# A change to a kernel

A Trainium2 kernel in Tile. Each change is traced through the code before it is run; then its result is given, and at the end why.

## The inputs

From the reference program:

~~~python
D_MODEL = 1024
BATCH = 1
SEQ = 512
DEPTH = 1
HEAD_DIM = 64
SWA_Q_HEADS = 8
SWA_KV_HEADS = 2
SWA_GROUP = SWA_Q_HEADS // SWA_KV_HEADS
WINDOW = 128
DIFF_HEADS = 4
DIFF_V_DIM = 2 * HEAD_DIM
SWA_WIDTH = SWA_Q_HEADS * HEAD_DIM
DIFF_WIDTH = DIFF_HEADS * DIFF_V_DIM
MIX_WIDTH = SWA_WIDTH + DIFF_WIDTH
QA_COLS = SWA_Q_HEADS * HEAD_DIM
KA_COLS = SWA_KV_HEADS * HEAD_DIM
VA_COLS = SWA_KV_HEADS * HEAD_DIM
QB_COLS = DIFF_HEADS * 2 * HEAD_DIM
KB_COLS = DIFF_HEADS * 2 * HEAD_DIM
VB_COLS = DIFF_HEADS * DIFF_V_DIM
IN_COLS = QA_COLS + KA_COLS + VA_COLS + QB_COLS + KB_COLS + VB_COLS
IN_SPLITS = (QA_COLS, QA_COLS + KA_COLS, QA_COLS + KA_COLS + VA_COLS,
             QA_COLS + KA_COLS + VA_COLS + QB_COLS,
             QA_COLS + KA_COLS + VA_COLS + QB_COLS + KB_COLS)
Q_BLOCK = 128
D_FF = 4 * D_MODEL
CONV_WIDTH = 3
EPS = 1e-6
N_HEADS = 16
ATTN_WIDTH = N_HEADS * HEAD_DIM
KV_LATENT = 128
IDX_HEADS = 8
IDX_DIM = 64
TOPK_MAX = 256
RNN_WIDTH = 1024
def setup_inputs(seed=0):
    out = dict(first_inputs(seed))
    for name, value in second_inputs(seed + 1).items():
        if name != "x":
            out[name + "_2"] = value
    return out
def setup_inputs(seed=0):
    import zlib
    import numpy as np
    out = dict(_drawn_inputs(seed))
    spreads = {}
    factors = {'diff_lq1': 8.0,
     'conv_b': 2.714,
     'norm_gain_2': 6.655,
     'b_merge_2': 37.799,
     'kv_norm_gain_2': 8.0,
     'idx_ln_gain_2': 8.0,
     'idx_ln_bias_2': 8.0,
     'conv_b_2': 24.26,
     'b_rg_a_2': 64.0,
     'b_rg_x_2': 64.0,
     'final_norm_gain_2': 31.111}
    for name, (base, spread) in spreads.items():
        noise = np.random.default_rng([zlib.crc32(name.encode()), seed]).standard_normal(out[name].shape)
        drawn = base * np.exp(spread * noise) if base else spread * noise
        out[name] = __import__('jax').numpy.asarray(drawn.astype(out[name].dtype))
    for name, factor in factors.items():
        out[name] = (out[name] * factor).astype(out[name].dtype)
    return out
~~~

## The kernel

This version passes the check below. Parts that the changes do not touch are left out, as marked.

~~~python
import math
from contextlib import ExitStack
import numpy as np
import concourse.bacc as _bacc
import concourse.bass as bass
import concourse.tile as tile
from concourse import mybir
from concourse._compat import with_exitstack
from concourse.bass_utils import run_bass_kernel_spmd
F32 = mybir.dt.float32
F32R = mybir.dt.float32r
AF = mybir.ActivationFunctionType
OP = mybir.AluOpType
P = 128
S = 512
D = 1024
KT = D // P
BIG = 1e30
NEG = -3e38
EPS = 1e-6
LAMBDA_INIT = 0.8 - 0.6 * math.exp(-0.0)
NSLOT = 52
PRM = dict(q1=6, q2=2.8, qm=2.5, qe=0.7, la=6, lead=0.61, lt=-0.071, ll=0.08, lw=0.11, k7=8, tk='xr4', nw=3, nm=6, wb=0.37, xb=-0.84, pe=0.35, lp=-0.03, LT=0.2, LD=0.13, LA=0.14, LP=0.1)
NRAW = 3
NWT = 4
def _alibi(n):
    def pow2(m):
        start = 2.0 ** (-8.0 / m)
        return [start ** (i + 1) for i in range(m)]
    if math.log2(n).is_integer():
        s = pow2(n)
    else:
        c = 2 ** int(math.floor(math.log2(n)))
        s = pow2(c) + pow2(2 * c)[0::2][: n - c]
    return [float(v) for v in np.array(sorted(s, reverse=True), dtype=np.float32)]
SLOPES = _alibi(12)
SLOPES2 = [float(np.float32(2.0 ** (-8.0 * (h + 1) / 16))) for h in range(16)]
PERM_A = np.concatenate([np.r_[t * 64:(t + 1) * 64, (t + 4) * 64:(t + 5) * 64] for t in range(4)])
MRS = ((0, 1), (2, 3), (4,), (5, 6, 7))
ORD = ["kb0", "qb0", "kb1", "qb1", "vb0", "vb1", "kb2", "qb2", "kb3", "qb3", "vb2", "vb3"]
UNITS = (["ka", "qa0", "qa1", "qa2", "qa3", "va"]
         + ORD
         + [f"wo{f}" for f in range(8)])
NG = 4
for _g in range(NG):
    for _j in range(8):
        UNITS += [f"ug{_g * 8 + _j}", f"uv{_g * 8 + _j}"]
        if _j == 0 and _g >= 1:
            UNITS += [f"dn{_g - 1}_{f}" for f in range(8)]
UNITS += [f"dn{NG - 1}_{f}" for f in range(8)]
UNITS += ["ckv", "kw"] + [f"qi{t}" for t in range(4)]
for _f in range(0, 8, 2):
    UNITS += [f"xr{_f}", f"xr{_f + 1}", f"gr{_f}", f"gr{_f + 1}"]
# ... lines 54 to 61 left out
UIDX = {n: i for i, n in enumerate(UNITS)}
NU = len(UNITS)
VEC_SPEC = [("attn_pre", 8), ("swa_out", 4), ("subln", 1), ("attn_post", 8), ("ffn_pre", 8),
# ... lines 65 to 70 left out
VOFF = {}
# ... lines 72 to 75 left out
NV = _o
CON_SPEC = [("ident", 128), ("tab", 512), ("swa", 256), ("cmask", 128), ("cdup", 128)]
COFF = {}
# ... lines 79 to 82 left out
NCON = _o
def _unit_arrays(i):
# ... lines 85 to 87 left out
    def seg(w, base, f):
        return w[:, base + f * P: base + (f + 1) * P]
    qa = w_in[:, :512][:, PERM_A]
    w_out = np.concatenate([i["w_out"][0][:512][PERM_A], i["w_out"][0][512:]], axis=0)
    kw = np.zeros((D, P), np.float32)
    kw[:, :72] = w_in2[:, o2[3]:o2[3] + 72]
    w_up, w_dn = i["w_up"][0], i["w_down"][0]
    for name in UNITS:
# ... lines 96 to 99 left out
        elif name == "ckv":
            u = seg(w_in2, o2[1], 0)
        elif name == "kw":
            u = kw
        elif name[:2] == "vb":
            p, f = divmod(int(name[2:]), 2)
            u = w_in[f * 512:(f + 1) * 512, o1[5] + p * 256:o1[5] + (p + 1) * 256]
        elif name.startswith("dn"):
            g, f = map(int, name[2:].split("_"))
            u = w_dn[g * D:(g + 1) * D, f * P:(f + 1) * P]
        elif name[0] == "q" and name[1:].isdigit():
            u = seg(w_in2, o2[0], int(name[1:]))
        else:
# ... lines 113 to 124 left out
def _pack(i):
    i = {k: np.asarray(v) for k, v in i.items()}
    wpk = np.empty((NU, P, KT * P), np.float32)
    for n, u in enumerate(_unit_arrays(i)):
        wpk[n] = u.reshape(-1, P, u.shape[1]).transpose(1, 0, 2).reshape(P, KT * P)
    def cols(v):
        return np.asarray(v).reshape(-1, P).T
    def rep(v):
        return np.broadcast_to(np.asarray(v).reshape(1, -1), (P, np.asarray(v).size))
    parts = {"attn_pre": cols(i["attn_pre_g"]), "swa_out": cols(i["swa_out_g"][0][PERM_A]),
# ... lines 135 to 139 left out
             "kvg": cols(i["kv_norm_gain_2"]), "ilg": cols(np.tile(i["idx_ln_gain_2"][0], 2)),
             "ilb": cols(np.tile(i["idx_ln_bias_2"][0], 2)),
# ... lines 142 to 173 left out
    A = np.ascontiguousarray
    return {"xt": A(xt), "wpk": wpk, "vec": A(vec), "con": A(con), "wukv": A(wukv).reshape(P, 4, S), "wrg": A(wrg).reshape(P, 4, S)}
FULL = slice(0, S)
HALF = (slice(0, 256), slice(256, 512))
_END = object()
class _Eng:
    def __init__(self, b, key, eng):
        self.b, self.key, self.eng = b, key, eng
    def __getattr__(self, op):
        f, b, key = getattr(self.eng, op), self.b, self.key
        def call(*a, **k):
            r = f(*a, **k)
            b.account(key, op, a, k)
            return r
        return call
class _NC:
    def __init__(self, b, nc):
        for n, k in (("tensor", "T"), ("vector", "D"), ("scalar", "A"), ("gpsimd", "P"), ("sync", "S")):
            setattr(self, n, _Eng(b, k, getattr(nc, n)))
class _Gen:
    __slots__ = ("gen", "ready", "hint", "prio")
FAM = {AF.Exp: 0, AF.Sqrt: 3, AF.Gelu_apprx_tanh: 11, AF.Sigmoid: 2, AF.Silu: 18}
LAT = {}
class _Build:
    def __init__(self, tc, ctx, ins, out, dbg=None):
        self.tc, self.ins, self.out, self.dbg = tc, ins, out, dbg
        self.realnc = tc.nc
        self.nc = _NC(self, tc.nc)
        E = ctx.enter_context
        self.big = E(tc.tile_pool(name="big", bufs=1))
        self.wpool = E(tc.tile_pool(name="wpool", bufs=1))
        self.slots = E(tc.tile_pool(name="slots", bufs=1))
        self.pers = E(tc.tile_pool(name="pers", bufs=1))
        self.small = E(tc.tile_pool(name="small", bufs=1))
        self.psum = E(tc.tile_pool(name="psum", bufs=1, space=bass.MemoryType.PSUM))
        E(tc.manual_schedule())
        self.W, self.raw, self.hi = {}, {}, {}
        self.n_dma = self.n_hi = self.n_lo = 0
        self.live, self.la, self.cur, self.crit = 0, 3, 0, 0
        self.cnt = 0
        self.active, self.queues = [], []
        self.T = {}
        self.free = dict(T=0.0, D=0.5, A=0.6, P=0.6, S=-0.5)
        self.wf, self.rf = {}, {}
        self.fam = None
        self.rawrel, self.wrel = {}, [0.0] * NWT
        self.fin, self.issued = 0.0, 0
        LAT.update(T=PRM["LT"], D=PRM["LD"], A=PRM["LA"], P=PRM["LP"], S=3.2)
        self.psn = dict(mm=0, lg=0, pt=0, o=0)
        self.psrel = {k: [0.0, 0.0] for k in self.psn}
        self.mmt, self.nlg = ("mm",), 0
    def nm(self, name):
        self.cnt += 1
        return f"{name}_{self.cnt}"
    def slot(self, name, dt=F32):
        return self.slots.tile([P, S], dt, name=self.nm(name), tag="s", bufs=NSLOT)
    def sm(self, name, n):
        return self.small.tile([P, n], F32, name=self.nm(name), tag=f"sm{n}", bufs=16)
    def region(self, ap):
        d = ap.ap
        st = d[0][0]
        lo = ap.offset % st if st else 0
        w = 1
        for a, n in list(d)[1:]:
            w += a * (n - 1)
        if ap.name.startswith("ps_"):
            return ap.name, range(0, 1)
        return ap.name, range(lo // P, (lo + w - 1) // P + 1)
    def when(self, ap):
        n, r = self.region(ap)
        f = self.wf.get(n, {})
        return max(f.get(i, 0.0) for i in r)
    def account(self, key, op, args, kw):
        aps = [a for a in list(args) + list(kw.values()) if isinstance(a, bass.AP)]
        outs = [a for n, a in kw.items() if n in ("out", "accum_out") and isinstance(a, bass.AP)]
        if "out" not in kw:
            outs.append(args[0])
        oid = set(id(a) for a in outs)
        n = max(a.free_size() if callable(a.free_size) else a.free_size for a in aps)
        t = self.free[key]
        t00 = t
        for a in aps:
            nm, r = self.region(a)
            f = self.wf.get(nm)
            if f and not (key == "T" and id(a) in oid):
                t = max([t] + [f.get(i, 0.0) for i in r])
            if id(a) in oid:
                f = self.rf.get(nm)
                if f:
                    t = max([t] + [f.get(i, 0.0) for i in r])
        if key == "T":
            n = outs[0].free_size() if callable(outs[0].free_size) else outs[0].free_size
            m = args[1].free_size() if callable(args[1].free_size) else args[1].free_size
            if op == "transpose":
                c = 0.109
            elif args[1].dtype == F32R:
                c = max(n / 2400.0, 0.1) + 0.003
            elif m <= 64:
                c = max(n / 930.0, 0.08)
            else:
                c = max(4 * n / 2400.0, 0.21) + 0.004
        elif key == "D":
            c = 0.07 + n * 0.00104
            if op == "tensor_copy" and not any(a.name.startswith("ps_") for a in aps):
                c = 0.07 + n * 0.00052
            if op in ("tensor_tensor_scan", "scalar_tensor_tensor"):
                c += 0.06
            elif op == "tensor_scalar" and not any(a.name.startswith("ps_") for a in aps):
                c = 0.13 + n * 0.00052
        elif key == "A":
            c = 0.094 + n * 0.000833
            if any(a.name.startswith("ps_") for a in aps):
                c -= 0.042
            c += n * 0.000182 * sum(isinstance(kw.get(x), bass.AP) for x in ("scale", "bias"))
            if "accum_out" in kw:
                c += 0.093
            if op == "activation":
                f = args[2] if len(args) > 2 else kw["func"]
                if f == AF.Tanh:
                    f = self.fam if self.fam is not None and self.fam != 3 else 0
                else:
                    f = FAM.get(f)
                if f is not None and f != self.fam:
                    self.fam = f
                    c += 1.28
        elif key == "P":
            c = 0.15 + n * 0.0021
        else:
            c = n * P * 4 / 350000.0
        e = t + c
        self.free[key] = e
        for a in aps:
            nm, r = self.region(a)
            f = (self.wf if id(a) in oid else self.rf).setdefault(nm, {})
            for i in r:
                f[i] = max(f.get(i, 0.0), e + LAT[key])
        if key != "S":
            self.fin = max(self.fin, e + LAT[key])
        self.last = (t, e)
        self.issued += 1
    def vp(self, n, bias=0.0):
        now = self.free["T"]
        p = max(self.free["P"], now) + PRM["pe"] + bias
        return self.nc.gpsimd if p < max(self.free["D"], now) else self.nc.vector
    def ps(self, tag):
        assert self.psn[tag] < 2
        self.psn[tag] += 1
        t = self.psum.tile([P, S], F32, name=self.nm("ps_" + tag), tag=tag, bufs=2)
        q = self.psrel[tag]
        q.sort()
        self.wf[t.name] = {0: 0.0}
        self.rf[t.name] = {0: q.pop(0)}
        return t
    def rel(self, *ps):
        for p in ps:
            tag = p.name.split("_")[1]
            self.psn[tag] -= 1
            self.psrel[tag].append(max(self.rf[p.name].get(0, 0.0), self.wf[p.name].get(0, 0.0)))
    def psw(self, tag, n=1):
        while self.psn[tag] + n > 2 or sorted(self.psrel[tag])[n - 1] > self.free["T"] + PRM["lp"]:
            yield "T"
        if n == 1:
            return self.ps(tag)
        return [self.ps(tag) for _ in range(n)]
    def psm(self, tag):
        tags = self.mmt if tag == "mm" else (tag,)
        self.until(lambda: any(self.psn[t] < 2 for t in tags))
        tag = min((t for t in tags if self.psn[t] < 2), key=lambda t: min(self.psrel[t]))
        return self.ps(tag)
    def v(self, name, j=0):
        o, n = VOFF[name]
        return self.vec[:, o + j:o + j + 1]
    def vv(self, name):
        o, n = VOFF[name]
        return self.vec[:, o:o + n]
    def dump(self, name, ap):
        if self.dbg is not None:
            self.dbg(self.realnc, name, ap)
    def step(self, g):
        self.fin, n = 0.0, self.issued
        r = next(g.gen, _END)
        if r is _END:
            self.active.remove(g)
            return True
        g.hint = r
        g.ready = self.fin
        return self.issued > n
    def spawn(self, gen, prio=5, hint=None):
        g = _Gen()
        g.gen, g.ready, g.hint, g.prio = gen, 0.0, hint, prio
        self.active.append(g)
        self.active.sort(key=lambda x: x.prio)
    def new_queue(self, period):
        q = dict(items=[], period=period, at=0.0)
        self.queues.append(q)
        return q
    def ok(self, g):
        now, h, lead = self.free["T"], g.hint, PRM["lead"]
        if h is None:
            return g.ready <= now + lead
        if h == "T":
            return g.ready <= now + PRM["lt"]
        if h == "L":
            return self.cur >= UIDX[PRM["tk"]] and max(g.ready, self.free["D"]) <= now + PRM["ll"]
        if h == "E":
            d, p = max(self.free["D"], now), max(self.free["P"], now)
            return max(g.ready, p if p + PRM["pe"] < d else d) <= now + lead
        return max(g.ready, self.free[h]) <= now + lead
    def sched(self):
        for _ in range(4):
            some = False
            self.weights(True)
            for g in list(self.active):
                if self.ok(g) and self.step(g):
                    some = True
            for q in self.queues:
                while q["items"] and self.free["T"] >= q["at"] and q["items"][0][0]():
                    q["at"] = max(q["at"], self.free["T"] - q["period"]) + q["period"]
                    self.spawn(q["items"].pop(0)[1])
                    some = True
            self.weights(False)
            if not some:
                break
    def until(self, pred):
        n = 0
        while not pred():
            self.sched()
            if pred():
                break
            self.free["T"] += 0.2
            n += 1
            assert n < 3000, [(g.gen.__qualname__, g.gen.gi_frame.f_lineno, g.ready, g.hint) for g in self.active]
    def drain(self):
        self.until(lambda: not self.active and not any(q["items"] for q in self.queues))
    def dma_w(self, upto):
        while self.n_dma <= min(upto, NU - 1):
            i = self.n_dma
            r = self.wpool.tile([P, KT * P], F32, name=f"wr{i}", tag="wr", bufs=NRAW)
            if i >= NRAW:
                self.rf[r.name] = {j: self.rawrel[i - NRAW] for j in range(KT)}
            self.nc.sync.dma_start(r, self.ins["wpk"][i])
            self.raw[i] = r
            self.n_dma += 1
    def hi_w(self, upto):
        nc = self.nc
        while self.n_hi <= min(upto, NU - 1):
            i = self.n_hi
            self.dma_w(i)
            if self.live < NWT:
                self.live += 1
                h = self.wpool.tile([P, KT * P], F32R, name=f"wh{i}", tag="wh", bufs=NWT)
                if self.wrel:
                    self.rf[h.name] = dict.fromkeys(range(KT), self.wrel.pop(0))
                nc.scalar.activation(h, self.raw[i], AF.Copy)
                self.hi[i] = [h]
            else:
                self.hi[i] = [self.slot("sh", F32R), self.slot("sh", F32R)]
                for j, h in enumerate(self.hi[i]):
                    nc.scalar.activation(h, self.raw[i][:, j * S:(j + 1) * S], AF.Copy)
            self.n_hi += 1
    def lo_w(self, upto):
        nc = self.nc
        while self.n_lo <= min(upto, NU - 1):
            i = self.n_lo
            self.hi_w(i)
            hs, r = self.hi.pop(i), self.raw.pop(i)
            if len(hs) == 1:
                ls = [self.wpool.tile([P, KT * P], F32R, name=f"wl{i}", tag="wl", bufs=NWT)]
                self.vp(KT * P, PRM["wb"]).tensor_sub(ls[0], r, hs[0].bitcast(F32))
            else:
                ls = [self.slot("sl", F32R), self.slot("sl", F32R)]
                for j in range(2):
                    self.vp(S, PRM["wb"]).tensor_sub(ls[j], r[:, j * S:(j + 1) * S], hs[j].bitcast(F32))
            self.rawrel[i] = max(self.when(x) for x in ls)
            self.W[i] = (hs, ls)
            self.n_lo += 1
            self.dma_w(self.n_lo - 1 + NRAW)
    def weights(self, urgent):
        now = self.free["T"]
        if self.crit and not urgent:
            return
        tgt = min(self.cur + (1 if urgent else self.la), NU - 1)
        lead = PRM["lead"] if urgent else PRM["lw"]
        if self.n_lo < self.n_hi:
            i = self.n_lo
            if i <= tgt and max(self.when(self.hi[i][-1]),
                                  0.0 if urgent else min(self.free["D"], self.free["P"] + PRM["wb"])) <= now + lead:
                self.lo_w(i)
        if self.n_hi <= min(tgt, self.n_lo + 1) and self.n_hi < self.n_dma:
            i = self.n_hi
            if max(self.when(self.raw[i]), 0.0 if urgent else self.free["A"]) <= now + lead:
                self.hi_w(i)
    def drop_w(self, i):
        if len(self.W.pop(i)[0]) == 1:
            self.live -= 1
            self.wrel.append(self.free["T"])
    def mm3(self, ps, i, k, xs, sl, start, stop):
        nc = self.nc
        hs, ls = self.W[i]
        if len(hs) == 1:
            w = slice(k * P, (k + 1) * P)
            wh, wl = hs[0][:, w], ls[0][:, w]
        else:
            w = slice(k % 4 * P, (k % 4 + 1) * P)
            wh, wl = hs[k // 4][:, w], ls[k // 4][:, w]
        xh, xl = xs[k]
        nc.tensor.matmul(ps[:, sl], wh, xh[:, sl], start=start, stop=False)
        nc.tensor.matmul(ps[:, sl], wh, xl[:, sl], start=False, stop=False)
        nc.tensor.matmul(ps[:, sl], wl, xh[:, sl], start=False, stop=stop)
    def unit(self, name, xs, evac, tag="mm"):
        i = UIDX[name]
        self.cur = i
        ps = self.psm(tag)
        self.lo_w(i)
        for k in range(KT):
            self.mm3(ps, i, k, xs, FULL, k == 0, k == KT - 1)
            if k < KT - 1:
                self.sched()
        self.drop_w(i)
        self.spawn(evac(ps, FULL))
        self.sched()
    def group(self, names, xs, evacs, tags=("mm", "mm", "lg"), halves=None, outer="unit", ready=None, late=None,
              note=None):
        idx = [UIDX[n] for n in names]
        n = len(names)
        if halves is None:
            parts = [(FULL, tags)]
        else:
            parts = [(HALF[h], tags[n * h:n * h + n]) for h in range(2)]
        for pi, (sl, tg) in enumerate(parts):
            ps = [None] * n
            if isinstance(outer, list):
                order = outer
            elif outer == "unit":
# ... lines 508 to 514 left out
            for u, k in order:
                if ready is not None:
                    self.until(lambda: ready(u, k, sl))
                if idx[u] > self.cur:
                    self.cur = idx[u]
# ... lines 520 to 523 left out
                left[u] -= 1
                if note is not None and u == n - 1:
                    note["k"] = k
                if left[u] == 0:
                    if pi == len(parts) - 1:
                        self.drop_w(idx[u])
                    self.spawn(evacs[u](ps[u], sl))
                self.sched()
    def split(self, src, gain=None, name="x", dst=None, sl=FULL):
# ... lines 533 to 536 left out
        if gain is None:
            nc.scalar.activation(h[:, sl], src, AF.Copy)
            yield "E"
            self.vp(sl.stop - sl.start).tensor_sub(l[:, sl], src, h[:, sl].bitcast(F32))
        else:
            nc.scalar.activation(h[:, sl], src, AF.Identity, scale=gain)
# ... lines 543 to 545 left out
    def stack_q(self, src, scale=None):
        nc = self.nc
        A = [self.slot("sq0", F32R), self.slot("sq1", F32R)]
        R = (slice(0, 64), slice(64, 128))
# ... lines 550 to 563 left out
    def stack_k(self, src):
        nc = self.nc
        B = [self.slot("sk0", F32R), self.slot("sk1", F32R)]
        L = [self.slot("skl0", F32R), self.slot("skl1", F32R)]
        R = (slice(0, 64), slice(64, 128))
        for e in range(2):
            nc.gpsimd.memset(L[e][R[1 - e], :].bitcast(F32), 0.0)
        for e in range(2):
            yield "A"
# ... lines 573 to 580 left out
    def logits(self, pls, q, k, b, c0, c1, o=0):
        nc = self.nc
        if c1 - c0 < 256:
            c1 = c0 + 256
        w = slice(b * P, (b + 1) * P)
        for n, K in enumerate(k):
            for e in range(2):
                nc.tensor.matmul(pls[e][:, o:o + c1 - c0], q[e][:, w], K[e][:, c0:c1], start=n == 0, stop=n == 1)
    def new_xs(self):
        out = []
        for k in range(KT):
            out.append((self.big.tile([P, S], F32R, name=self.nm(f"xh{k}"), tag=f"xh{k}", bufs=1),
                        self.big.tile([P, S], F32R, name=self.nm(f"xl{k}"), tag=f"xl{k}", bufs=1)))
        return out
    def warm(self, func):
        w = self.sm("warm", 1)
        self.nc.scalar.activation(w, self.ones, func)
    def g_row(self, sq, scale, rb, sl=FULL, rows=P, post=1.0):
        nc = self.nc
        b0, b1 = sl.start // P, sl.stop // P
        n = b1 - b0
        sq = sq if isinstance(sq, list) else [sq]
        while max(self.when(q[:, sl]) for q in sq) > self.free["T"]:
            yield "T"
        ps = yield from self.psw("pt")
        for b in range(b0, b1):
            for j, q in enumerate(sq):
                for w in (0, 64):
                    nc.tensor.matmul(ps[w:w + 64, b - b0:b - b0 + 1], q[:rows, b * P + w:b * P + w + 64],
                                     self.ones[:rows, 0:1], start=(j == 0), stop=(j == len(sq) - 1))
        yield "D"
        u = self.sm("u", n)
# ... lines 613 to 638 left out
    def setup(self):
        nc, ins = self.nc, self.ins
        self.vec = self.pers.tile([P, NV], F32, name="vec")
        self.con = self.pers.tile([P, NCON], F32, name="con")
        self.vec0 = self.pers.tile([P, 8], F32, name="vec0")
        self.ones = self.pers.tile([P, 1], F32, name="ones")
        nc.vector.memset(self.ones, 1.0)
        self.xres = [self.big.tile([P, S], F32, name=f"xres{k}") for k in range(KT)]
# ... lines 647 to 653 left out
        for u in range(3):
            self.raw[u] = self.wpool.tile([P, KT * P], F32, name=f"wr{u}", tag="wr", bufs=NRAW)
        for n in ("x0", "v", "w00", "x1", "w10", "w20", "x2", "x3", "w01", "x4", "w11", "w21", "x5", "x6", "x7"):
            if n == "v":
                nc.sync.dma_start(self.vec0, ins["vec"][:, 0:8])
            elif n[0] == "x":
                nc.sync.dma_start(self.xres[int(n[1])], ins["xt"][:, int(n[1]), :])
            else:
                u, h = int(n[1]), int(n[2])
                nc.sync.dma_start(self.raw[u][:, h * S:(h + 1) * S], ins["wpk"][u, :, h * S:(h + 1) * S])
        self.n_dma = 3
        nc.sync.dma_start(self.con, ins["con"])
        nc.sync.dma_start(self.vec, ins["vec"])
        def c(n):
            o, w = COFF[n]
            return self.con[:, o:o + w]
        self.ident, self.tab, self.swa = c("ident"), c("tab"), c("swa")
        self.cmask, self.cdup = c("cmask"), c("cdup")
    def acc_sq(self, acc, src, sl, done=None, keep=8):
        nc = self.nc
        st = acc.setdefault(sl.start, dict(n=0, lst=[]))
        q = self.slot("sq")
        nc.scalar.activation(q[:, sl], src, AF.Square)
        n = st["n"]
        st["n"] += 1
        if not st["lst"] or n >= keep:
            st["lst"].append(q)
        else:
            yield "E"
            a = st["lst"][0][:, sl]
            while self.when(a) > self.free["T"] + PRM["lead"]:
                yield "E"
            self.vp(sl.stop - sl.start).tensor_add(a, a, q[:, sl])
        if done is not None:
            done[sl.start] += 1
    def start(self):
# ... lines 690 to 694 left out
        st = {"ok": [False] * KT, "r": False, "rt": self.pers.tile([P, 4], F32, name="rtok")}
        def one(k):
            while self.when(self.xres[k]) > self.free["T"] + PRM["lead"]:
                yield
            yield from self.split(self.xres[k], self.vec0[:, k:k + 1], dst=xs[k])
            st["ok"][k] = True
        def sqs():
            for k in range(KT):
                while not st["ok"][k]:
                    yield "A"
                self.spawn(self.acc_sq(acc, self.xres[k], FULL, done=dn), prio=3)
                yield "A"
            while dn[0] < KT:
                yield
            r = yield from self.g_row(acc[0]["lst"], 1.0 / D, rb)
            nc.vector.tensor_scalar(st["rt"], r, -0.5, None, op0=OP.mult)
            st["r"] = True
        st["w"] = [[False, False] for _ in range(3)]
        for u in range(3):
            self.live += 1
            self.W[u] = tuple([self.wpool.tile([P, KT * P], F32R, name=f"w{c}{u}", tag="w" + c, bufs=NWT)]
# ... lines 716 to 735 left out
    def block1(self):
        nc, T = self.nc, self.T
        xs, rb, st = self.start()
        negs = self.pers.tile([P, 8], F32, name="negs")
        lam_t = self.pers.tile([P, 1], F32, name="lam_t")
# ... lines 741 to 792 left out
        Y = [None] * 4
        ssw = self.pers.tile([P, 4], F32, name="ssw")
        def bc(v, n, w):
            return v.unsqueeze(2).to_broadcast([P, n, w])
        def swa(b):
# ... lines 798 to 818 left out
            def Lv(g, e, lo=0, hi=hi):
                return Ls[g, e][:, (g % 2) * 256 + lo:(g % 2) * 256 + hi]
# ... lines 821 to 825 left out
            for g in range(4):
                yield "A"
                for e in range(2):
                    h = 2 * g + e
                    L = Lv(g, e)
                    nc.scalar.activation(L, L, AF.Exp, bias=m2[:, h:h + 1], scale=-1.0, accum_out=l[:, h:h + 1])
            ek = self.sm("ek", 8)
            nc.scalar.activation(ek, sk, AF.Exp)
            yield "T"
            PT = {}
# ... lines 836 to 846 left out
            Ls.clear()
            lt = self.sm("lt", 8)
            nc.vector.tensor_add(lt, ek, l)
            rr = self.sm("r8", 8)
            nc.vector.reciprocal(rr, lt)
            yield "T"
            po = yield from self.psw("o")
# ... lines 854 to 862 left out
            PT = None
# ... lines 864 to 868 left out
            yield "A"
            nc.scalar.activation(self.slot("junk"), y, AF.Square, accum_out=ssw[:, b:b + 1])
            Y[b] = y
            st["swa"] = st.get("swa", 0) + 1
# ... lines 873 to 890 left out
        H = [dict(po=None, n=0) for _ in range(4)]
        def diff(h, b):
# ... lines 893 to 900 left out
            for e in range(2):
                yield "D"
                L = self.slot("Ld")
                nc.vector.tensor_tensor_reduce(out=L[:, :n], in0=self.tab[:, 384 - b * P:512], in1=pls[e][:, :n],
                                               op0=OP.add, op1=OP.min, scale=SLOPES[8 + h], scalar=3e38,
                                               accum_out=m[:, e:e + 1])
                self.rel(pls[e])
                Ls.append(L)
            pls = None
            for e in range(2):
                yield "A"
                nc.scalar.activation(Ls[e][:, :n], Ls[e][:, :n], AF.Exp, bias=m[:, e:e + 1], scale=-1.0,
                                     accum_out=l[:, e:e + 1])
            yield "D"
            if d["n"] == 0:
# ... lines 916 to 927 left out
            PT = self.slot("PTd")
# ... lines 929 to 933 left out
            while f"vb{h}" not in T:
                yield "T"
            while d["po"] is None and self.psn["o"] > 1:
                yield "T"
            if d["po"] is None:
# ... lines 939 to 945 left out
            PT = vt = None
            yield "A"
            nc.scalar.activation(self.slot("junk")[:, :P], po[:, b * P:(b + 1) * P], AF.Square, scale=rr,
                                 accum_out=d["ss"][:, b:b + 1])
            d["n"] += 1
            if d["n"] < 5:
# ... lines 952 to 973 left out
        self.group(["ka", "qa0", "qa1"], xs, [ev("ka"), ev("qa0", self.v("sca", 0)), ev("qa1", self.v("sca", 1))],
                   outer=[(0, 0), (0, 1), (1, 0), (1, 1), (2, 0), (2, 1)]
                   + [(u, k) for k in range(2, 8) for u in range(3)],
                   ready=lambda u, k, sl: st["ok"][k] and st["w"][u][k // 4])
        U = lambda n, e: self.unit(n, xs, e)
        self.mmt = ("mm", "o", "lg")
# ... lines 980 to 982 left out
        self.mmt, self.nlg = ("mm",), 0
        q1, q2 = self.new_queue(PRM["q1"]), self.new_queue(PRM["q2"])
        ok = lambda: all(f"qa{t}" in T for t in range(4)) and "va" in T and "consts" in T
        q1["items"] += [(ok, swa(b)) for b in (1, 2, 3, 0)] + [(ok, swa_norm())]
        def ev_vp(p, a, ps, out):
            while not st["r"]:
# ... lines 989 to 999 left out
        def vpair(p):
# ... lines 1001 to 1003 left out
            for b in range(4):
# ... lines 1005 to 1007 left out
                for k in range(KT):
# ... lines 1009 to 1011 left out
                    self.lo_w(i)
                    hs, ls = self.W[i]
                    if len(hs) == 1:
                        j, w = 0, slice(k % 4 * 256, (k % 4 + 1) * 256)
                    else:
                        j, w = k % 4 // 2, slice(k % 2 * 256, (k % 2 + 1) * 256)
                    o = ps[b // 2][:, b % 2 * 256:(b % 2 + 1) * 256]
                    xh, xl = xs[k]
                    nc.tensor.matmul(o, xh[:, t], hs[j][:, w], start=k == 0, stop=False)
                    nc.tensor.matmul(o, xh[:, t], ls[j][:, w], start=False, stop=False)
                    nc.tensor.matmul(o, xl[:, t], hs[j][:, w], start=False, stop=k == KT - 1)
                    if k % 2 == 0:
                        self.sched()
                if b % 2:
                    self.spawn(ev_vp(p, b // 2, ps[b // 2], out))
                    self.sched()
            hs = ls = None
            for i in (i0, i0 + 1):
                self.drop_w(i)
        for n in ORD:
# ... lines 1032 to 1037 left out
            if n[0] == "q":
                q2["items"] += [(lambda h=h: f"kb{h}" in T and f"qb{h}" in T and "consts" in T, diff(h, b))
                                for b in (3, 2, 1, 0)]
        q1["period"] = q2["period"] = PRM["qe"]
        q1["at"] = q2["at"] = 0.0
    def phase_wo(self):
        nc = self.nc
        mix = self.mix
        ys = [self.slot("yo") for _ in range(8)]
        acc = {}
        done = {0: 0, 256: 0}
        def ev_o(f):
            def fn(ps, sl):
                yield "A"
                hs = [s for s in HALF if sl in (FULL, s)]
                gs = [self.acc_sq(acc, ps[:, s], s, done=done, keep=PRM["k7"]) for s in hs]
                for g in gs:
                    r = next(g, _END)
                    if r is not _END:
                        self.spawn(g, prio=0, hint=r)
                nc.scalar.activation(ys[f][:, sl], ps[:, sl], AF.Copy)
                self.rel(ps)
            return fn
        self.until(lambda: all(mix[k] is not None for k in range(PRM["nm"])))
        E = [ev_o(f) for f in range(8)]
        N = [f"wo{f}" for f in range(8)]
        self.la = PRM["la"]
        self.group(N[:4], mix, E[:4], tags=("mm", "mm", "lg", "lg"), outer="k", late=list(range(PRM["nm"], 8)),
                   ready=lambda u, k, sl: mix[k] is not None and (u < 2 or self.nlg == 16))
        self.drain()
        self.unit(N[4], mix, E[4])
        self.warm(AF.Sqrt)
        nx = self.boundary(ys, acc, done, "attn_post", "ffn_pre", "x1_")
        self.group(N[5:], mix, E[5:], tags=("mm", "mm", "lg", "lg", "o", "o"), halves=True)
        mix.clear()
        return nx
    def boundary(self, ys, acc, done, post, pre, dname):
        nc = self.nc
        nx = dict(xs=self.new_xs(), ok={0: [False] * KT, 256: [False] * KT}, rb=self.slot("rbn"),
                  rok={0: False, 256: False})
        rp = self.slot("rp")
        acc2, done2 = {}, {0: 0, 256: 0}
        def one(k, s):
            X = self.xres[k][:, s]
            yield "D"
            nc.vector.scalar_tensor_tensor(ys[k][:, s], ys[k][:, s], self.v(post, k), rp[:, s],
                                           op0=OP.mult, op1=OP.mult)
            yield "E"
            self.vp(256, PRM["xb"]).tensor_add(X, X, ys[k][:, s])
            yield "A"
            h, l = nx["xs"][k]
            nc.scalar.activation(h[:, s], X, AF.Identity, scale=self.v(pre, k))
            yield "D"
            nc.vector.scalar_tensor_tensor(l[:, s], X, self.v(pre, k), h[:, s].bitcast(F32),
                                           op0=OP.mult, op1=OP.subtract)
            nx["ok"][s.start][k] = True
            self.spawn(self.acc_sq(acc2, X, s, done=done2), prio=2, hint="A")
        def chain(s):
            while done[s.start] < 8:
                yield
            self.crit += 1
            yield from self.g_row(acc[s.start]["lst"], 1.0 / D, rp, s)
            self.crit -= 1
            for k in range(KT):
                self.spawn(one(k, s), prio=1)
            while done2[s.start] < 8:
                yield
            yield from self.g_row(acc2[s.start]["lst"], 1.0 / D, nx["rb"], s)
            nx["rok"][s.start] = True
            if s.start:
# ... lines 1108 to 1112 left out
    def rescale(self, nx, pre, xs2, qk):
        nc = self.nc
        while not nx["rok"][256]:
            yield
        for k in range(KT):
            while qk["k"] < k:
                yield "D"
            yield "D"
            t = self.slot("xn")
            nc.vector.scalar_tensor_tensor(t, self.xres[k], self.v(pre, k), nx["rb"], op0=OP.mult, op1=OP.mult)
            self.spawn(self.resplit(k, t, xs2), prio=1, hint="A")
    def resplit(self, k, t, xs2):
        xs2[k] = yield from self.split(t, None, dst=(
            self.big.tile([P, S], F32R, name=self.nm("xh"), tag=f"xh{k}", bufs=1),
            self.big.tile([P, S], F32R, name=self.nm("xl"), tag=f"xl{k}", bufs=1)))
    def ffn(self, nx):
# ... lines 1129 to 1135 left out
        def conv(ps, sl, j):
# ... lines 1137 to 1148 left out
            c = self.slot("c")
            nc.scalar.activation(c, u, AF.Identity, bias=self.v("cb", j), scale=self.v("cw2", j))
            yield "D"
            nc.vector.scalar_tensor_tensor(c[:, 1:], u[:, :S - 1], self.v("cw1", j), c[:, 1:], op0=OP.mult,
# ... lines 1153 to 1157 left out
        def conv2(ps, j):
            yield "A"
            c = self.slot("c")
            nc.scalar.activation(c, ps, AF.Identity, bias=self.v("cb", j), scale=self.v("cw2", j))
            yield "D"
            nc.vector.scalar_tensor_tensor(c[:, 1:], ps[:, :S - 1], self.v("cw1", j), c[:, 1:], op0=OP.mult,
                                           op1=OP.add)
            nc.vector.scalar_tensor_tensor(c[:, 2:], ps[:, :S - 2], self.v("cw0", j), c[:, 2:], op0=OP.mult,
                                           op1=OP.add)
            self.rel(ps)
            yield "A"
            return c
        def ev_g(j):
            def f(ps, sl):
                c = yield from (conv(ps, sl, j) if j < 3 else conv2(ps, j))
                if c is None:
                    return
                nc.scalar.activation(c, c, AF.Gelu_apprx_tanh)
                hold[j] = c
            return f
        def ev_u(j):
            def f(ps, sl):
                c = yield from (conv(ps, sl, 32 + j) if j < 3 else conv2(ps, 32 + j))
                if c is None:
                    return
                while j not in hold:
                    yield
                yield "E"
                g = hold.pop(j)
                self.vp(S).tensor_mul(c, c, g)
                yield "A"
                act[j] = yield from self.split(c, None, name="act")
            return f
        def ev_d(g, f):
            def fn(ps, sl):
# ... lines 1193 to 1201 left out
                if g == NG - 1:
                    for s in HALF:
                        if sl == FULL or sl == s:
                            self.spawn(self.acc_sq(yacc, fs[f][:, s], s, done=done, keep=PRM["k7"]), prio=0, hint="A")
                            yield "A"
            return fn
        def need(g):
            self.until(lambda: all(j in act for j in range(8 * g, 8 * g + 8)))
            return [act[j] for j in range(8 * g, 8 * g + 8)]
        def drop(g):
            for j in range(8 * g, 8 * g + 8):
                del act[j]
        self.group(["ug0", "uv0", "ug1"], xs, [ev_g(0), ev_u(0), ev_g(1)],
                   tags=("mm", "mm", "lg", "lg", "o", "o"), halves=True, outer="k",
                   ready=lambda u, k, sl: nx["ok"][sl.start][k])
        self.la = 3
        xs2 = [None] * KT
        qk = {"k": -1}
# ... lines 1220 to 1222 left out
        self.mmt = ("mm", "o", "lg")
        self.group(["ug3", "uv3"], xs2, [ev_g(3), ev_u(3)], outer="k", ready=lambda u, k, sl: xs2[k] is not None)
        for g in range(NG):
            for j in range(8 * g, 8 * g + 8):
                if j > 3:
                    self.unit(f"ug{j}", xs2, ev_g(j))
                    self.unit(f"uv{j}", xs2, ev_u(j))
                if j == 8 * g and g >= 1:
                    a = need(g - 1)
                    for f in range(8):
# ... lines 1233 to 1236 left out
        N = [f"dn{g}_{f}" for f in range(8)]
        E = [ev_d(g, f) for f in range(8)]
        self.until(lambda: all(j in act for j in range(8 * g, 8 * g + 6)))
        a = [act.get(8 * g + k) for k in range(8)]
        def rd(u, k, sl):
            a[k] = act.get(8 * g + k)
            return a[k] is not None
        self.la = PRM["la"]
        self.mmt = ("mm",)
        self.group(N[:3], a, E[:3], outer="k", late=[6, 7], ready=rd)
        self.drain()
        for f in (3, 4):
# ... lines 1249 to 1254 left out
    def block2(self, nx):
        nc, T = self.nc, self.T
        xs, rb = nx["xs"], nx["rb"]
        wuk, wuv, wrg, wrt = [], [], [], []
        for n in range(4):
            t = self.slot("wrg")
            nc.scalar.dma_start(t, self.ins["wrg"][:, n, :])
            wrt.append(t)
        for n in range(2):
            t = self.slot("wuv")
            nc.scalar.dma_start(t, self.ins["wukv"][:, 2 + n, :])
            wuv.append(t)
        cell = {}
        def g_sp():
# ... lines 1269 to 1280 left out
            p = self.pers.tile([P, 8], F32, name="spp")
# ... lines 1282 to 1288 left out
            mx = self.sm("mx8", 8)
            nc.vector.tensor_scalar(mx, lam, -1.0, 0.0, op0=OP.mult, op1=OP.max)
            nc.vector.tensor_add(p, p, mx)
            nc.vector.tensor_scalar(p, p, -8.0, None, op0=OP.mult)
            cell["sp"] = p
        def ev(name, scale=None):
# ... lines 1295 to 1312 left out
            return f
        self.group(["ckv", "kw", "qi0"], xs, [ev("ckv"), ev("kw"), ev("qi0", 0.125)],
                   tags=("mm", "mm", "lg", "lg", "o", "o"), halves=True, outer="k",
                   ready=lambda u, k, sl: nx["ok"][sl.start][k])
        self.la = 3
        xs2 = [None] * KT
        qk = {"k": -1}
        Dt = {0: self.tab[:, 384:512]}
        V = [[None, None] for _ in range(4)]
        def prep():
            while "kw" not in T:
                yield
            kw = T.pop("kw")
            yield "T"
            pk = yield from self.psw("lg")
            nc.tensor.matmul(pk, self.cdup[:64, :], kw[:64, :], start=True, stop=True)
            yield "A"
            kc = self.slot("kc")
# ... lines 1331 to 1336 left out
            for b in range(4):
                nc.tensor.transpose(pw[:, b * 8:(b + 1) * 8], kw[64:72, b * P:(b + 1) * P], self.ident[64:72, 64:72])
            yield "D"
            wi = self.pers.tile([P, 32], F32, name="wi")
# ... lines 1341 to 1351 left out
        def prep_c():
# ... lines 1353 to 1362 left out
            W = []
# ... lines 1364 to 1385 left out
            W = None
            cell["V"] = True
        def wsum(a, rl, b, j, n, cnt):
            w = T["wi"][:, b * 8 + j:b * 8 + j + 1]
            if j == 0:
                nc.vector.tensor_scalar(a[:, :n], rl[:, :n], w, None, op0=OP.mult)
            else:
                nc.vector.scalar_tensor_tensor(a[:, :n], rl[:, :n], w, a[:, :n], op0=OP.mult, op1=OP.add)
            cnt[0] += 1
            return
            yield
# ... lines 1397 to 1444 left out
        R = {}
        def ev_xr(f):
            def fn(ps, sl):
                yield "A"
                c = self.slot("xrc")
                nc.scalar.activation(c, ps, AF.Identity, bias=self.v("c2b", f), scale=self.v("c2w3", f))
                for d in (1, 2, 3):
                    yield "D"
                    nc.vector.scalar_tensor_tensor(c[:, d:], ps[:, :S - d], self.v(f"c2w{3 - d}", f), c[:, d:],
                                                   op0=OP.mult, op1=OP.add)
                self.rel(ps)
                R[f] = dict(c=c)
            return fn
        def lru(f0):
            F = (f0, f0 + 1)
# ... lines 1460 to 1523 left out
        hx = [None] * 8
        def ev_act(name, func, bias=None):
            def fn(ps, sl):
                yield "A"
                t = self.slot("g")
                if bias is None:
                    nc.scalar.activation(t, ps, func)
                else:
                    nc.scalar.activation(t, ps, func, bias=bias)
                self.rel(ps)
                T[name] = t
            return fn
        def ev_wr(f):
            def fn(ps, sl):
                yield "D"
                g = T[f"mr{f}"]
                nc.vector.tensor_mul(g, g, ps)
                self.rel(ps)
            return fn
        def prep_g():
            for t in wrt:
                yield "A"
                wrg.append((yield from self.split(t, None, name="wg")))
            wrt.clear()
# ... lines 1548 to 1564 left out
        def splitk(n, t):
            while self.when(t) > self.free["T"] + PRM["lead"]:
                yield
            yield "A"
            wuk.append((yield from self.split(t, None, name="wk")))
# ... lines 1570 to 1573 left out
        nw = PRM["nw"]
# ... lines 1575 to 1599 left out
        def mla(t, b):
# ... lines 1601 to 1606 left out
            for e in range(2):
                yield "D"
                L = self.slot("Lm")
# ... lines 1610 to 1662 left out
        qm = self.new_queue(PRM["qm"])
# ... lines 1664 to 1668 left out
        def ev_ma(f):
            return ev_act(f"ma{f}", AF.Sigmoid, self.v("bmerge", f))
# ... lines 1671 to 1678 left out
        def ev_wa(f):
            def fn(ps, sl):
                yield "D"
                g = T.pop(f"ma{f}")
                nc.vector.tensor_mul(g, g, ps)
                self.rel(ps)
                yield "E"
                self.vp(S).tensor_add(g, g, T.pop(f"mr{f}"))
                self.dump(f"mixed{f}", g)
                yield "A"
                mx[f] = yield from self.split(g, None, name="mx")
            return fn
# ... lines 1691 to 1696 left out
        def ev_w2(f):
            def fn(ps, sl):
                yield "D"
                x = self.xres[f]
                nc.vector.tensor_add(x[:, sl], x[:, sl], ps[:, sl])
                self.rel(ps)
                for s in HALF:
                    if sl == FULL or sl == s:
                        self.spawn(self.acc_sq(acc, x[:, s], s, done=done, keep=PRM["k7"]), prio=0, hint="A")
                        yield "A"
            return fn
        fh = self.pers.tile([P, 8], F32, name="fh")
        nc.vector.tensor_scalar(fh, self.vv("fin"), -0.5, None, op0=OP.mult)
        late = {}
        def prescale(f):
            while done[256] <= f:
                yield
            yield "A"
            if 3 not in late:
                late[3] = self.slot("o")
            nc.scalar.activation(late[3][:, (f - 3) * 256:(f - 2) * 256], self.xres[f][:, 256:], AF.Identity,
                                 scale=fh[:, f:f + 1])
# ... lines 1719 to 1768 left out
        N = [f"w2{f}" for f in range(8)]
        E = [ev_w2(f) for f in range(8)]
# ... lines 1771 to 1781 left out
    def all(self):
        self.setup()
        self.block1()
        nx = self.phase_wo()
        self.T.clear()
        nx = self.ffn(nx)
        self.block2(nx)
@with_exitstack
def kernel_body(ctx: ExitStack, tc: tile.TileContext, ins, out, dbg=None):
    _Build(tc, ctx, ins, out, dbg).all()
_INS = [("xt", (P, KT, S)), ("wpk", (NU, P, KT * P)), ("vec", (P, NV)), ("con", (P, NCON)),
        ("wukv", (P, 4, S)), ("wrg", (P, 4, S))]
def kernel(**inputs):
    arrays = _pack(inputs)
    nc = _bacc.Bacc("TRN2", target_bir_lowering=False, num_devices=1)
    ins = {n: nc.dram_tensor(f"in_{n}_dram", s, F32, kind="ExternalInput").ap() for n, s in _INS}
    out = nc.dram_tensor("out_0_dram", (P, KT, S), F32, kind="ExternalOutput").ap()
    with tile.TileContext(nc) as tc:
        kernel_body(tc, ins, out)
    nc.finalize() if not nc.is_finalized() else None
    res = run_bass_kernel_spmd(nc, [{f"in_{n}_dram": arrays[n] for n, _ in _INS}], core_ids=[0])
    o = np.asarray(res.results[0]["out_0_dram"])
    return np.ascontiguousarray(o.transpose(1, 0, 2).reshape(D, S).T).reshape(1, S, D)
~~~

## The check

Each version is built for the chip and then run in the instruction-level simulator with its race detector on. The run must end, and the outputs must be finite and agree with the reference within bounds. A version can fail by a data race, a semaphore race, a deadlock, NaN or inf, wrong values, a read of memory that it has not written, or a refusal by the build. The simulator fills memory that was never written with NaN and refuses most reads of bytes that still belong to an earlier tile. Tile gives a tile its slot at its first write; tiles of one tag take their slots in the order in which the code first writes them, while other ready work may be reordered; a deadlock over slots is found when the kernel is built.

## Change 1, to the kernel above

~~~diff
--- before.py
+++ after.py
@@ -19,7 +19,7 @@
 NEG = -3e38
 EPS = 1e-6
 LAMBDA_INIT = 0.8 - 0.6 * math.exp(-0.0)
-NSLOT = 52
+NSLOT = 30
 PRM = dict(q1=6, q2=2.8, qm=2.5, qe=0.7, la=6, lead=0.61, lt=-0.071, ll=0.08, lw=0.11, k7=8, tk='xr4', nw=3, nm=6, wb=0.37, xb=-0.84, pe=0.35, lp=-0.03, LT=0.2, LD=0.13, LA=0.14, LP=0.1)
 NRAW = 3
 NWT = 4
~~~

### Trace

1. The diff has one hunk. `NSLOT = 52` becomes `NSLOT = 30`. Its printed use is `self.slots.tile([P, S], dt, ..., tag="s", bufs=NSLOT)`. That is one SBUF tag of [128, 512] four-byte tiles, 2048 bytes per partition each. No PSUM bank, semaphore, operand, shape or index changes.

2. Space: does the smaller pool still fit? The tag goes from 52 × 2 KiB = 104 KiB to 60 KiB. The total shrinks by 44 KiB, so no allocation can newly run out of space.

3. Does anything in the issue order adapt to the slot count? PSUM tags are counted: `assert self.psn[tag] < 2` and `psw` yields while both are held. `slot()` only creates a tile and counts nothing. `weights`, `ok`, `sched` and `account` read clocks and never `NSLOT`. Tile starts under `tc.manual_schedule()`, and the Python loop emits the same instruction order with 30 slots as with 52. The question is therefore whether that order ever holds more than 30 slots at once.

4. Who takes slots for weights? `hi_w` uses the `wh` tag only while `self.live < NWT` (4). Otherwise it makes two `sh` slots, and `lo_w` adds two `sl` slots. A spilled unit thus costs up to four slots, two from its ACT copy and two more from the `lo_w` subtraction, until the matmuls that read them.

5. In `phase_wo`, `mix` holds eight operand pairs. The allocation inside `split` is left out, but `dst` defaults to None, while `new_xs` tiles are passed explicitly as `dst`; the producers of `mix` are left out too. With slot-backed pairs, `mix` is 16 slots. `self.mm3` reads `xh` and `xl` of every k for every `wo` unit, and `mix.clear()` comes only after the `wo5..wo7` group. All 16 stay live to the last `wo` matmul.

6. Middle trip: `group(N[:4], ..., outer="k")` keeps wo0..wo3 live together, because `drop_w` runs only when a unit's `left[u]` reaches 0. Four units fill `NWT`, or are themselves partly in slots. With `PRM["la"]` = 6 and `cur` at wo3, the non-urgent target is six units further: wo4..wo7, ug0, uv0. The group has 4 × 8 × 3 = 96 matmuls of about 0.216 µs, about 21 µs. A unit's DMA is modelled at 524288 / 350000 = 1.5 µs and its ACT copy at about 0.95 µs, so several units can be prepared in that time. Four spilled units cost 16 slots: 16 + 16 = 32, above 30 before any `ys`, `sq` or attention tile is counted. How many spill depends on the modelled clocks, so a second count is useful.

7. Last trip: `group(N[5:], ..., halves=True)`. After the first half all eight `ys[f]` have been written (`nc.scalar.activation(ys[f][:, sl], ...)`), and each is read later by `one`. The second half still reads all of `mix`. That is 16 + 8 = 24. `acc_sq` keeps one `sq` per half, making 25 to 26, and `rp` plus `rbn` can add two. wo5..wo7 remain live because `drop_w` waits for the last part, and `self.la` is still 6. One further unit fits in the pool, and the next one spills four slots: about 30 to 32, with later units adding four each.

8. Could an over-full order merely stall? Suppose the next `sh` copy finds no slot. It sits on ScalarE, whose queue the Trainium skill describes as strict FIFO. Slots held by `mix` are released only after wo matmuls. Those matmuls need PSUM tiles evacuated by `nc.scalar.activation(ys[f]...)`, and later weights need their own ACT copies, all behind the blocked copy. The release waits for work behind the requester: a cycle.

9. Is pressure confined to this phase? In `ffn`, `need(g)` gathers eight `act` pairs from `split(c, None, name="act")`, again 16 slots on the same reading. The last `dn` group sets `la` to 6 with further operands live, and `fs[f]` is kept for eight outputs (its allocation is left out). There 16 plus spilled weights at four each approaches the same limit. Block 1 also keeps four `stack_k` tiles per key unit, and two query tiles per `stack_q`. These counts are partly hidden and only add to the concern.

10. Data hazards: names and readers are unchanged, and Tile orders a reused slot after its earlier accessors. Neither stale bytes nor a race follows from fewer slots.

11. Weighing: the only effect is slot pressure against a fixed issue order that ignores the count. The printed lines put about 32 or more live tiles in `phase_wo`, with releases behind blocked ScalarE work. The hidden allocation in `split` leaves some doubt. The forecast is a slot deadlock found when the kernel is built.

Verdict before the run: it deadlocks (chance of passing: 4 in 100).

### Result

The version deadlocked.

~~~text
DeadlockException: Deadlock detected!
Tile wr24_2155 (needed by I-2156, InstDMACopy from kernel.py::185) is waiting for a slot of tag 'wr' of pool 'wpool' (bufs=3); all of that tag's slots are held by wr21_1786, wr22_1847, wr23_1874.
Tile vtok_420_1987 (needed by I-1988, InstActivation from kernel.py::185) is waiting for a slot of tag 's' of pool 'slots' (bufs=30); all of that tag's slots are held by Ld_408_1928, Ld_418_1980, Ld_419_1985, PTd_375_1765, PTd_378_1780, PTd_392_1858, PTd_401_1915, mixh_241_1290, mixh_258_1350, mixh_272_1395, mixh_288_1451, mixh_308_1523, mixh_348_1677, mixl_242_1291, mixl_259_1351, mixl_273_1396, mixl_289_1452, mixl_309_1524, mixl_349_1678, sh_385_1829, sh_386_1830, sk0_356_1700, sk1_357_1701, skl0_358_1702, skl1_359_1703, sl_394_1870, sl_395_1871, sq0_389_1843, sq1_390_1844, vtok_399_1897.
If the tiles on a line above must be live at the same time, raise bufs= for their tag or give some of them another tag.
  line 1799, in kernel: with tile.TileContext(nc) as tc:
~~~

## Why change 1 failed

Another version passed the same check. Against the failing version (the hunks that bear on the fault; 8 others are left out):

~~~diff
--- before.py
+++ after.py
@@ -19,8 +19,8 @@
 NEG = -3e38
 EPS = 1e-6
 LAMBDA_INIT = 0.8 - 0.6 * math.exp(-0.0)
-NSLOT = 30
-PRM = dict(q1=6, q2=2.8, qm=2.5, qe=0.7, la=6, lead=0.61, lt=-0.071, ll=0.08, lw=0.11, k7=8, tk='xr4', nw=3, nm=6, wb=0.37, xb=-0.84, pe=0.35, lp=-0.03, LT=0.2, LD=0.13, LA=0.14, LP=0.1)
+NSLOT = 52
+PRM = dict(q1=6, q2=2.8, qm=2.5, qe=0.7, la=6, lead=0.61, lt=-0.071, ll=0.08, lw=0.11, k7=8, tk='xr4', nw=3, nm=6, pe=0.35, lp=-0.03, LT=0.2, LD=0.13, LA=0.14, LP=0.1)
 NRAW = 3
 NWT = 4
 def _alibi(n):
~~~

`NSLOT = 30` gives tag `s` 30 slots while the emission order stays as it was: `slot()` only passes the count on as `bufs` and nothing in `weights`, `ok`, `sched` or `account` reads it, and `E(tc.manual_schedule())` is in force.

The message shows the block 1 attention stage. Its 30 holders add up as 6 `mixh` + 6 `mixl` + 3 `Ld` + 4 `PTd` + 2 `sk` + 2 `skl` + 2 `sq` + 2 `sh` + 2 `sl` + 1 `vtok` = 30. `vtok_420_1987`, first written by activation I-1988, is number 31.

The twelve `mix` tiles go only after the `wo` matmuls. The `Ld` tiles are exponentiated on ScalarE by `nc.scalar.activation(Ls[e]...)`. For `Ld_418` and `Ld_419` that likely comes behind I-1988, as do the matmuls freeing the stacked tiles; the message names no releasing instructions. I-1988 thus waits for work behind itself.

The `wr24` line is likely a consequence: `wr21` (`wo3`) is freed by its `hi_w` copy and `lo_w` subtraction, and the copy runs on ScalarE too.

The deciding rule, from the message: tiles of one tag that must be live at once need at least as many `bufs`. Restoring `NSLOT = 52` cures it. The original kernel passed with 52 and with the old `wb` and `xb`, so the constant alone suffices.

On a chip. The build stops while the instructions are being ordered, so no program exists and nothing reaches a chip.

The trace in hindsight. The cause was right, the place wrong. Step 3 decided it: a fixed order against a smaller, uncounted pool.

Step 9, "only add to the concern", is false: the build stopped in block 1, on `vtok_420`. Step 11 put the overflow "in `phase_wo`"; the message shows only 12 `mix` slots, not 16, and no `yo` tile among the holders. Step 6's "Four spilled units cost 16 slots" was a guess; the holders include four weight tiles, likely one unit. Its later counts, and step 7's, were not run. Step 8's blocked `sh` copy was really the `vtok` activation.

Step 5's doubt is settled: `mixh` and `mixl` do sit in tag `s`. The counts for block 1 lay largely in the partly left-out `diff`, `stack_q`, `stack_k` and `ev_vp` and the left-out `swa_norm`.

To carry over. When a change lowers `bufs` of a shared tag under a manual schedule, count the tiles of that tag held at once in every phase, the earliest first, and check whether a blocked first write sits ahead of the work that frees them.
